# A change to a kernel

A Trainium2 kernel in Tile for eight cores. Each change is traced through the code before it is run; then its result is given, and at the end why.

## The inputs

From the reference program:

~~~python
D_MODEL = 2048
BATCH = 1
SEQ = 512
DEPTH = 1
D_MIX = D_MODEL
ATT_WIDTH = D_MIX // 2
ATT_HEADS = 16
ATT_HEAD_DIM = ATT_WIDTH // ATT_HEADS
DILATED_PATTERNS = ((128, 1), (512, 4), (2048, 16))
GLA_WIDTH = D_MIX - ATT_WIDTH
GLA_HEADS = 4
GLA_KEY_WIDTH = GLA_WIDTH // 2
GLA_DK = GLA_KEY_WIDTH // GLA_HEADS
GLA_DV = GLA_WIDTH // GLA_HEADS
GLA_GATE_RANK = 16
GLA_GATE_NORM = 16.0
GLA_CHUNK = 64
REL_BUCKETS = 32
REL_MAX_DIST = 1024
EPS = 1e-6
NEG_INF = -1e30
PROJ_SIZES = (ATT_WIDTH, ATT_WIDTH, ATT_WIDTH, ATT_WIDTH,
              GLA_KEY_WIDTH, GLA_KEY_WIDTH, GLA_WIDTH, GLA_WIDTH,
              GLA_GATE_RANK, GLA_GATE_RANK)
PROJ_COLS = int(sum(PROJ_SIZES))
PROJ_SPLITS = [int(s) for s in np.cumsum(PROJ_SIZES)[:-1]]
kernel_name = "hybrid_dilated_attn_gla_block"
_drawn_inputs = setup_float32
def setup_float32(seed: int = 0) -> dict:
    key = jax.random.key(0)
    ks = jax.random.split(key, 14)
    f32 = jnp.float32
    x = jax.random.normal(ks[0], (BATCH, SEQ, D_MODEL), f32)
    c = jax.random.normal(ks[1], (BATCH, D_MODEL), f32)
    w_cond = jax.random.normal(ks[2], (DEPTH, D_MODEL, 3 * D_MODEL), f32) * (0.5 * D_MODEL ** -0.5)
    b_cond = jax.random.normal(ks[3], (DEPTH, 3 * D_MODEL), f32) * 0.02
    w_in = jax.random.normal(ks[4], (DEPTH, D_MODEL, PROJ_COLS), f32) * (D_MODEL ** -0.5)
    gla_gate_up_fwd = jax.random.normal(ks[5], (DEPTH, GLA_GATE_RANK, GLA_KEY_WIDTH), f32) * (GLA_GATE_RANK ** -0.5)
    gla_gate_bias_fwd = jax.random.normal(ks[6], (DEPTH, GLA_KEY_WIDTH), f32) * 0.01
    gla_gate_up_bwd = jax.random.normal(ks[7], (DEPTH, GLA_GATE_RANK, GLA_KEY_WIDTH), f32) * (GLA_GATE_RANK ** -0.5)
    gla_gate_bias_bwd = jax.random.normal(ks[8], (DEPTH, GLA_KEY_WIDTH), f32) * 0.01
    gla_norm_gain = 1.0 + 0.02 * jax.random.normal(ks[9], (DEPTH, GLA_WIDTH), f32)
    rel_bias = jax.random.normal(ks[10], (REL_BUCKETS, ATT_HEADS), f32) * 0.5
    w_out = jax.random.normal(ks[11], (DEPTH, D_MIX, D_MODEL), f32) * (D_MIX ** -0.5)
    final_gain = 1.0 + 0.02 * jax.random.normal(ks[12], (D_MODEL,), f32)
    return {"x": x, "c": c, "w_cond": w_cond, "b_cond": b_cond, "w_in": w_in,
            "gla_gate_up_fwd": gla_gate_up_fwd, "gla_gate_bias_fwd": gla_gate_bias_fwd,
            "gla_gate_up_bwd": gla_gate_up_bwd, "gla_gate_bias_bwd": gla_gate_bias_bwd,
            "gla_norm_gain": gla_norm_gain, "rel_bias": rel_bias, "w_out": w_out,
            "final_gain": final_gain}
def setup_float32(seed=0):
    import zlib
    import numpy as np
    out = dict(_drawn_inputs(seed))
    spreads = {}
    factors = {'b_cond': 3.817,
     'gla_gate_up_fwd': 3.991,
     'gla_gate_bias_fwd': 49.709,
     'gla_gate_up_bwd': 3.325,
     'gla_gate_bias_bwd': 42.043,
     'gla_norm_gain': 29.018,
     'rel_bias': 5.499,
     'final_gain': 8.358}
    for name, (base, spread) in spreads.items():
        noise = np.random.default_rng([zlib.crc32(name.encode()), seed]).standard_normal(out[name].shape)
        drawn = base * np.exp(spread * noise) if base else spread * noise
        out[name] = __import__('jax').numpy.asarray(drawn.astype(out[name].dtype))
    for name, factor in factors.items():
        out[name] = (out[name] * factor).astype(out[name].dtype)
    return out
def setup_inputs():
    return {k: jnp.asarray(v).astype(jnp.bfloat16) for k, v in setup_float32(0).items()}
~~~

## The kernel

This version passes the check below.

~~~python
import numpy as np
import ml_dtypes
from concourse import mybir
import concourse.bass as bass
from concourse.libnrt import PhysicalAddress, get_dma_mask_from_physical, logical_to_physical_core_id
BF = mybir.dt.bfloat16
F32 = mybir.dt.float32
U16 = mybir.dt.uint16
ACT = mybir.ActivationFunctionType
ALU = mybir.AluOpType
GROUP = [list(range(8))]
EPS = 1e-6
def input_shard_spec():
    return {}
def _bucket(rel):
    n = np.abs(rel)
    large = 8 + (np.log(np.maximum(n, 1) / 8) / np.log(1024 / 8) * 8).astype(np.int32)
    large = np.minimum(large, 15)
    return np.where(rel > 0, 16, 0) + np.where(n < 8, n, large)
def _constants():
    delta = np.arange(1024) - 511
    bucket = _bucket(delta)
    onehot = np.zeros((32, 1024), np.float32)
    onehot[bucket, np.arange(1024)] = 1.0
    count = (np.abs(delta) <= 64).astype(np.int32)
    count += (delta % 4 == 0) & (np.abs(delta) <= 256)
    count += delta % 16 == 0
    logc = np.where(count > 0, np.log(np.maximum(count, 1)), -1e30).astype(np.float32)
    j = np.arange(128)[:, None]
    i = np.arange(128)[None, :]
    bf = ml_dtypes.bfloat16
    tri = np.stack([np.eye(128), np.eye(128)[::-1], j <= i, j >= i, (j - i) % 64 == 0], axis=1).astype(bf)
    return onehot.astype(bf), np.stack([logc, logc]), tri
def kernel(tc, ins, outs):
    nc = tc.nc
    onehot_d, logc_d, tri_d = [nc.inline_tensor(a, name=n) for a, n in zip(_constants(), ("onehot", "logc", "tri"))]
    fdram = nc.dram_tensor("fdram", [2, 1024], F32)
    x = ins["x"][0]
    wc = ins["w_cond"][0].rearrange("(p j) n -> p j n", j=16)
    wi = ins["w_in"][0].rearrange("(k p) n -> p k n", p=128)
    wo_d = ins["w_out"][0].rearrange("(k p) n -> p k n", p=128)
    out = outs[0][0]
    pid = nc.sync.partition_id()
    pidg = nc.gpsimd.partition_id()
    nc.scalar.preload_act_table_set("natural_log_exp_and_others")
    def after(a, b, kind=mybir.DependencyClass.Sync):
        tc.add_manual_dep(a.ins, b.ins.name, mybir.DependencyInfo(kind, mybir.DependencyReason.DATA), reason="pace")
    def order(a, b):
        after(a, b, mybir.DependencyClass.NoSync)
    with tc.sbuf_pool(name="sb", bufs=1) as sb, tc.psum_pool(name="ps", bufs=2) as ps:
        def T(shape, dt, name, bufs=1, tag=None):
            return sb.tile(shape, dt, name=name, bufs=bufs, tag=tag or name)
        def acc(shape, name):
            return ps.tile(shape, F32, name=name, tag="acc", bufs=4)
        def sps(shape, name):
            return ps.tile(shape, F32, name=name, tag="s", bufs=2)
        def trp(shape, name):
            return ps.tile(shape, BF, name=name, tag="tr", bufs=2)
        xab = [T([128, 2, 8, 2, 2, 64], BF, f"xab{i}", tag=f"xab{i}") for i in range(2)]
        mod = T([128, 8, 4], F32, "mod")
        wlrg = T([128, 8, 64], BF, "wlrg")
        ssg = T([128, 4], F32, "ssg")
        gvt = T([128, 4, 128], BF, "gvt")
        ggt = T([128, 4, 128], BF, "ggt")
        aall = [T([128, 8, 128], BF, f"aall{b}") for b in range(4)]
        zall = [T([128, 8, 130], F32, f"zall{b}") for b in range(4)]
        x1 = T([128, 1024], BF, "x1")
        nc.sync.dma_start(out=x1[:], in_=x[bass.ds(pid * 64, 64), :].rearrange("t (h f) -> h t f", h=2))
        tri = T([128, 5, 128], BF, "tri")
        nc.scalar.dma_start(out=tri[:], in_=tri_d[:, :, :])
        ident, flip = tri[:, 0, :], tri[:, 1, :]
        cT = T([128, 16], BF, "cT")
        nc.scalar.dma_start(out=cT[:], in_=ins["c"][0].rearrange("(p j) -> p j", j=16))
        onehot = T([32, 1024], BF, "onehot")
        nc.scalar.dma_start(out=onehot[:], in_=onehot_d[:, :])
        wlr = T([128, 64], BF, "wlr")
        wT1 = T([128, 16, 256], BF, "wT1")
        wlrp = T([128, 16, 128], BF, "wlrp")
        nc.gpsimd.memset(wlrp[:], 0.0)
        wcs = T([128, 16, 512], BF, "wcs", tag="big")
        for js in (slice(0, 4), slice(4, 8), slice(8, 12), slice(12, 14), slice(14, 16)):
            for lo, off in ((256, 0), (0, 2048)):
                nc.sync.dma_start(out=wcs[:, js, lo:lo + 256], in_=wc[:, js, bass.ds(pid * 256 + off, 256)])
        brow = T([1, 2, 256], BF, "brow")
        nc.gpsimd.dma_start(out=brow[:], in_=ins["b_cond"][0:1].rearrange("o (t n) -> o t n", t=3)[:, 0:2, bass.ds(pidg * 256, 256)])
        rel = T([32, 2], BF, "rel")
        nc.gpsimd.dma_start(out=rel[:], in_=ins["rel_bias"][:, bass.ds(pidg * 2, 2)])
        logc = []
        for hf in range(2):
            t = T([2, 512], F32, "logc", tag="g", bufs=2)
            nc.gpsimd.dma_start(out=t[:], in_=logc_d[:, hf * 512:(hf + 1) * 512])
            logc.append(t)
        nc.gpsimd.dma_start(out=wlr[:].rearrange("p (j n) -> p j n", j=2), in_=wi[:, bass.ds(pidg * 2, 2), 7168:7200])
        up = T([128, 2, 128], BF, "up")
        nc.vector.memset(up[:], 0.0)
        ones = T([1, 1], BF, "ones")
        nc.vector.memset(ones[:], 1.0)
        one128 = T([128, 128], BF, "one128")
        nc.vector.memset(one128[:], 1.0)
        zero4 = T([128, 4], BF, "zero4")
        nc.vector.memset(zero4[:], 0.0)
        nc.vector.memset(zero4[:, 0:2], 1.0)
        epst = T([128, 1], F32, "epst")
        nc.vector.memset(epst[:], EPS)
        lns = T([128, 1], F32, "lns")
        nc.vector.memset(lns[:], float(np.log(128.0 ** -0.5)))
        nhalf = T([128, 4], F32, "nhalf")
        nc.vector.memset(nhalf[:], -0.5)
        lrT = T([128, 512], BF, "lrT")
        aq = [T([128, 512], BF, f"aq{h}") for h in range(2)]
        lr1 = T([128, 64], BF, "lr1")
        nc.vector.memset(lr1[:], 0.0)
        nc.vector.memset(lr1[32:33, :], 1.0)
        pair = T([128, 128], F32, "pair")
        nc.vector.tensor_copy(pair[:], tri[:, 4, :])
        ce = T([128, 16], F32, "ce")
        nc.scalar.activation(ce[:], cT[:], ACT.Exp, scale=-1.0)
        nc.vector.tensor_scalar_add(ce[:], ce[:], 1.0)
        nc.vector.reciprocal(ce[:], ce[:])
        sc = T([128, 16], BF, "sc")
        nc.vector.tensor_mul(sc[:], ce[:], cT[:])
        sq = T([128, 1024], BF, "sq")
        ssx = T([128, 1], F32, "ssx")
        rx = T([128, 1], F32, "rx")
        nc.scalar.activation(sq[:], x1[:], ACT.Square, accum_out=ssx[:])
        pss = sps([128, 1], "pss")
        nc.tensor.matmul(pss[:], pair[:], ssx[:], start=True, stop=True)
        nc.scalar.activation(rx[:], pss[:], ACT.Ln, bias=epst[:], scale=1.0 / 2048)
        nc.scalar.activation(rx[:], rx[:], ACT.Exp, scale=-0.5)
        xn = T([128, 1024], BF, "xn")
        nc.vector.tensor_scalar(xn[:], x1[:], rx[:], None, ALU.mult)
        xT1 = [T([128, 4, 128], BF, f"xT1{i}") for i in range(2)]
        for i in range(2):
            tp = trp([128, 4, 128], "tp")
            for j in range(4):
                itp = nc.tensor.transpose(tp[:, j, :], xn[:, (4 * i + j) * 128:(4 * i + j + 1) * 128], ident)
            if i == 0:
                nc.vector.tensor_copy(xT1[i][:], tp[:])
            else:
                nc.scalar.copy(xT1[i][:], tp[:])
        gq = T([128, 512], BF, "gq")
        gk = T([128, 512], BF, "gk")
        gall = T([128, 8, 512], BF, "gall")
        shared = [t[:] for t in (*xab, mod, wlrg, lrT, gvt, ggt, gq, gk, ssg, gall, *aall, *zall)]
        with tc.collective(replica_groups=GROUP, shared_outs=shared, sems=22) as cc:
            sems = iter(cc.sems)
            def send(dst, srct):
                sem = next(sems)
                n = cc.remote_dma_broadcast_einops(dst, srct, remote_sem=sem, repeat="R p f -> S p R f")
                return lambda: cc.wait_inc(sem, n, acquire=[dst])
            def chip(arm):
                rank = arm.logical % 8
                return rank, [PhysicalAddress.from_phys(logical_to_physical_core_id(arm.logical - rank + r, 0)) for r in range(8)]
            def to(arm, pa):
                return dict(pid=pa.pnc, routing_id=pa.rid, dma_engine_mask=get_dma_mask_from_physical(arm.pa.phys, pa.phys))
            def arms():
                for arm in tc.SwitchCoreId([mybir.EngineType.Pool], n=128):
                    rank, pas = chip(arm)
                    def put(r, dst, src_, sem):
                        cc.remote_dma(dst, src_, remote_sem=sem, **to(arm, pas[r]))
                        return get_dma_mask_from_physical(arm.pa.phys, pas[r].phys).bit_count()
                    yield rank, pas, put
            def send_root(dst, srct):
                sem = next(sems)
                for rank, pas, put in arms():
                    put(0, dst[:, rank, :], srct, sem)
                    if rank == 0:
                        n = sum(get_dma_mask_from_physical(p.phys, pas[0].phys).bit_count() for p in pas)
                        cc.wait_inc(sem, n, acquire=[dst])
            rwlr = send(wlrg[:], wlr[:])
            def gather_x(i, q, k=None):
                if k is not None:
                    return send(xab[i][:, q, :, k].rearrange("p r b c -> p r (b c)"), xT1[i][:, 2 * q + k, :])
                return send(xab[i][:, q].rearrange("p r a b c -> p r (a b c)"), xT1[i][:, 2 * q:2 * q + 2, :].rearrange("p a b -> p (a b)"))
            rx = [gather_x(0, 0)]
            pm = sps([128, 4], "pm")
            order(nc.tensor.matmul(pm[:], ident, zero4[:], start=True, stop=False, skip_group_check=True), itp)
            bro = [brow[:, 1, 0:128], brow[:, 1, 128:256], brow[:, 0, 0:128], brow[:, 0, 128:256]]
            for n in range(4):
                nc.tensor.matmul(pm[:, n:n + 1], bro[n], ones[:], start=False, stop=False, skip_group_check=True)
            for j in range(16):
                for n in range(4):
                    ipm = nc.tensor.matmul(pm[:, n:n + 1], wcs[:, j, n * 128:(n + 1) * 128], sc[:, j:j + 1],
                                     start=False, stop=(j == 15 and n == 3), skip_group_check=True)
                if j == 7:
                    ipm7 = ipm
            mod1 = T([128, 4], F32, "mod1")
            modi = nc.vector.tensor_copy(mod1[:], pm[:])
            rmod = send(mod[:], mod1[:])
            rx.append(gather_x(0, 1))
            fss = []
            for hf in range(2):
                cols = slice(hf * 512, (hf + 1) * 512)
                pf = sps([2, 512], "pf")
                ipf = nc.tensor.matmul(pf[:], rel[:], onehot[:, cols], start=True, stop=True)
                order(ipf, ipm)
                fs = T([2, 512], F32, "fs", tag="sbt", bufs=2)
                ifs = nc.vector.tensor_add(fs[:], pf[:], logc[hf][:])
                order(ifs, modi)
                fss.append(fs)
                if hf == 0:
                    ifs0 = ifs
            rx.append(gather_x(1, 0))
            after(cc.last_trigger, ifs)
            for hf in range(2):
                order(nc.gpsimd.dma_start(out=fdram[:, hf * 512:(hf + 1) * 512], in_=fss[hf][:]), cc.last_trigger)
            gn = T([128, 1], BF, "gn")
            ign = nc.gpsimd.dma_start(out=gn[:], in_=ins["gla_norm_gain"][0, bass.ds(pidg * 128, 128)].unsqueeze(1))
            order(ign, cc.last_trigger)
            for k in range(2):
                rx.append(gather_x(1, 1, k))
                order(cc.last_trigger, ign)
            hcol = (pidg // 2) * 128
            order(nc.gpsimd.dma_start(out=up[0:16, 0, :], in_=ins["gla_gate_up_fwd"][0, :, bass.ds(hcol, 128)]), cc.last_trigger)
            order(nc.gpsimd.dma_start(out=up[16:32, 1, :], in_=ins["gla_gate_up_bwd"][0, :, bass.ds(hcol, 128)]), cc.last_trigger)
            order(nc.gpsimd.dma_start(out=up[32:33, 0, :], in_=ins["gla_gate_bias_fwd"][0:1, bass.ds(hcol, 128)]), cc.last_trigger)
            iup = nc.gpsimd.dma_start(out=up[32:33, 1, :], in_=ins["gla_gate_bias_bwd"][0:1, bass.ds(hcol, 128)])
            order(iup, cc.last_trigger)
            rwlr()
            rx[0]()
            rmod()
            for r in rx[1:]:
                r()
            def wload(name, off, gate=None):
                w = T([128, 16, 128], BF, name, tag="w", bufs=3)
                i = nc.sync.dma_start(out=w[:], in_=wi[:, :, bass.ds(off, 128)])
                if gate is not None:
                    after(i, gate)
                return w
            wi2 = ins["w_in"][0].rearrange("(h k p) n -> p h k n", p=128, h=2)
            wT1h = wT1[:].rearrange("p (h k) n -> p h k n", h=2)
            for lo, hi, gates in ((0, 2, (ipm7, modi)), (2, 4, (modi, modi)), (4, 8, (ifs0, ifs0))):
                for h in range(2):
                    i = nc.sync.dma_start(out=wT1h[:, h, lo:hi, 0:256], in_=wi2[:, h, lo:hi, bass.ds((pid // 2) * 256 + (pid % 2) * 1024 + 5120, 256)])
                    after(i, gates[h])
            w2 = T([128, 2, 16, 128], BF, "w2", tag="xab1")
            wav, wag = w2[:, 0], w2[:, 1]
            nc.scalar.copy(wlrp[:, :, 0:32], wlrg[:].rearrange("p r (j n) -> p (r j) n", j=2))
            KORDER = [q * 2 + h * 8 + k for q in range(3) for h in range(2) for k in range(2)] + [6, 14, 7, 15]
            hT = T([128, 16, 512], BF, "hT")
            for n, kt in enumerate(KORDER):
                src_ = xab[(kt % 8) // 4][:, (kt % 4) // 2, :, kt % 2, kt // 8, :]
                dst = hT[:, kt, :].rearrange("p (r t) -> p r t", r=8)
                s1, s2 = mod[:, kt // 2, kt % 2:kt % 2 + 1], mod[:, kt // 2, 2 + kt % 2:3 + kt % 2]
                if n in (2, 5, 8, 11):
                    nc.scalar.activation(dst, src_, ACT.Identity, bias=s2, scale=s1)
                else:
                    ihT = nc.vector.tensor_scalar(dst, src_, s1, s2, ALU.mult, ALU.add)
            wt = T([128, 512], BF, "wt")
            nc.vector.memset(wt[:], 0.0)
            for t in aq:
                order(nc.vector.memset(t[:], 0.0), ihT)
            wf = acc([128, 512], "wf")
            for n in range(3):
                iwf = nc.tensor.matmul(wf[:], wt[:, 0:128], wt[:], start=(n == 0), stop=(n == 2))
                order(iwf, ipf)
            pT1 = [acc([128, 256], "pT1") for _ in range(4)]
            plr = sps([128, 64], "plr")
            for n, kt in enumerate(KORDER):
                for b in range(4):
                    iT1 = nc.tensor.matmul(pT1[b][:], hT[:, kt, b * 128:(b + 1) * 128], wT1[:, kt, :], start=(n == 0), stop=(n == 15))
                    if n == 0 and b == 0:
                        order(iT1, iwf)
                    if n == 4 and b == 0:
                        iT4 = iT1
            hown = T([128, 16, 64], BF, "hown")
            hTh, hoh = [t[:].rearrange("p (h k) n -> p h k n", h=2) for t in (hT, hown)]
            for ks in (slice(0, 6), slice(6, 8)):
                order(nc.gpsimd.tensor_copy(hoh[:, :, ks, :], hTh[:, :, ks, bass.ds(pidg * 64, 64)]), iup)
            for n, kt in enumerate(KORDER):
                iplr = nc.tensor.matmul(plr[:], wlrp[:, kt, :], hown[:, kt, :], start=(n == 0), stop=(n == 15))
                if n == 0:
                    order(iplr, iT1)
            iT1 = iplr
            wg1 = T([128, 16, 128], BF, "wg1", tag="w", bufs=3)
            for q in range(2):
                for h in range(2):
                    ks = slice(8 * h + 4 * q, 8 * h + 4 * q + 4)
                    i = nc.sync.dma_start(out=wg1[:, ks, :], in_=wi[:, ks, bass.ds((pid % 2) * 512 + (pid // 2) * 128 + 4096, 128)])
                    after(i, iT4)
            K = tc.keep_in_program_order
            ev = T([128, 2, 4, 128], BF, "ev")
            ilr = K(nc.vector.tensor_copy(lr1[0:32, :], plr[0:32, :]))
            waq = T([128, 16, 128], BF, "waq", tag="w", bufs=3)
            for h, gate in ((0, ihT), (1, ilr)):
                for q in range(2):
                    ks = slice(8 * q + 4 * h, 8 * q + 4 * h + 4)
                    after(nc.sync.dma_start(out=waq[:, ks, :], in_=wi[:, ks, bass.ds(pid * 128, 128)]), gate)
            rlr = send(lrT[:].rearrange("p (r t) -> p r t", r=8), lr1[:])
            rlr()
            for b in range(4):
                iev = K(nc.scalar.copy(ev[:, :, b, :], pT1[b][:, 0:256].rearrange("p (s f) -> p s f", s=2)))
            wak = wload("wak", pid * 128 + 1024, iev)
            sv, sg = next(sems), next(sems)
            for rank, pas, put in arms():
                t, sem = (ggt, sg) if rank % 2 else (gvt, sv)
                for half in range(2):
                    put(rank - rank % 2 + half, t[:], ev[:, half], sem)
            cc.wait_inc(sv, 16, acquire=[gvt[:]])
            cc.wait_inc(sg, 16, acquire=[ggt[:]])
            def part(w, p, lo, hi, cols=slice(0, 512)):
                for n in range(lo, hi):
                    kt = KORDER[n]
                    i = K(nc.tensor.matmul(p[:], w[:, kt, :], hT[:, kt, cols], start=(n == 0), stop=(n == 15)))
                    if n == 0:
                        order(i, iT1)
            pg = sps([128, 512], "pg")
            part(wg1, pg, 0, 8)
            pzs = []
            for d in range(2):
                pz = acc([128, 512], "pz")
                K(nc.tensor.matmul(pz[:], up[:, d, :], lrT[:], start=True, stop=True))
                u = T([128, 512], F32, "u", bufs=2)
                K(nc.scalar.activation(u[:], pz[:], ACT.Abs))
                K(nc.scalar.activation(u[:], u[:], ACT.Exp, scale=-1.0))
                K(nc.scalar.activation(u[:], u[:], ACT.Ln, bias=1.0))
                pzs.append((pz, u))
            part(wg1, pg, 8, 16)
            gqk1 = T([128, 512], BF, "gqk1")
            igqk = K(nc.scalar.copy(gqk1[:], pg[:]))
            sq_sem, sk_sem = next(sems), next(sems)
            for rank, pas, put in arms():
                t, sem = (gk, sk_sem) if rank % 2 else (gq, sq_sem)
                for half in range(2):
                    put(rank - rank % 2 + half, t[:], gqk1[:], sem)
            cc.wait_inc(sq_sem, 16, acquire=[gq[:]])
            cc.wait_inc(sk_sem, 16, acquire=[gk[:]])
            M = T([128, 2, 896], F32, "M", tag="xab0")
            iM = K(nc.gpsimd.dma_start(out=M[:], in_=bass.AP(fdram, 0, [[1, 128], [1024, 2], [1, 896]])))
            after(iM, igqk)
            for t in zall:
                K(nc.gpsimd.memset(t[:], 0.0))
            for h, gate in ((0, iev), (1, igqk)):
                after(nc.sync.dma_start(out=w2[:, 0, 8 * h:8 * h + 8, :], in_=wi[:, 8 * h:8 * h + 8, bass.ds(pid * 128 + 2048, 128)]), gate)
            pq = acc([128, 512], "pq")
            part(waq, pq, 0, 16)
            fac = {}
            for d in range(2):
                pz, u = pzs[d]
                g = T([128, 512], F32, "g", bufs=2)
                K(nc.vector.scalar_tensor_tensor(g[:], pz[:], 0.0, u[:], ALU.min, ALU.subtract))
                cs = T([128, 513], F32, f"cs{d}")
                nc.vector.memset(cs[:, 0:1], 0.0)
                K(nc.vector.tensor_tensor_scan(cs[:, 1:513], g[:], g[:], 0.0, ALU.add, ALU.bypass))
                C = cs[:, 1:513] if d == 0 else cs[:, 0:512]
                m = T([128, 4], F32, f"m{d}")
                K(nc.vector.tensor_copy(m[:], cs[:, 64:512:128]))
                D = T([128, 4, 128], F32, "D", bufs=2)
                K(nc.vector.tensor_tensor(D[:], C.rearrange("p (c i) -> p c i", c=4), m[:].unsqueeze(2).to_broadcast([128, 4, 128]), ALU.subtract))
                sq_ = 1.0 / 16 if d == 0 else -1.0 / 16
                fq = T([128, 512], BF, f"fq{d}")
                fk = T([128, 512], BF, f"fk{d}")
                ifk = K(nc.scalar.activation(fk[:], D[:].rearrange("p c i -> p (c i)"), ACT.Exp, scale=-sq_))
                K(nc.scalar.activation(fq[:], D[:].rearrange("p c i -> p (c i)"), ACT.Exp, scale=sq_, bias=lns[:]))
                dm = T([128, 3], F32, f"dm{d}")
                K(nc.vector.tensor_tensor(dm[:], m[:, 1:4], m[:, 0:3], ALU.subtract))
                f = T([128, 3], F32, f"f{d}")
                ifac = K(nc.scalar.activation(f[:], dm[:], ACT.Exp, scale=1.0 / 16))
                if d == 0:
                    ifac0 = ifk
                fac[d] = (fq, fk, f)
            pqr = pq[:].rearrange("p (b t) -> p b t", b=4)[:, :, ::-1]
            iaq = K(nc.scalar.activation(aq[0][0:64, :].rearrange("p (b t) -> p b t", b=4), pqr[0:64], ACT.Copy, scale=0.125))
            wg = T([128, 16, 256], BF, "wg")
            after(nc.sync.dma_start(out=wg[:], in_=wc[:, :, bass.ds(pid * 256 + 4096, 256)]), ifac0)
            bg = T([128, 2], BF, "bg")
            for n in range(2):
                after(nc.sync.dma_start(out=bg[:, n:n + 1], in_=ins["b_cond"][0, bass.ds(pid * 256 + 4096 + n * 128, 128)].unsqueeze(1)), ifac0)
            pk = sps([128, 512], "pk")
            ak = T([128, 512], BF, "ak")
            wo = T([128, 16, 256], BF, "wo", tag="wT1")
            after(nc.sync.dma_start(out=wo[:, 8:16, :], in_=wo_d[:, 8:16, bass.ds(pid * 256, 256)]), iaq)
            for lo in (0, 8):
                after(nc.sync.dma_start(out=wag[:, lo:lo + 4, :], in_=wi[:, lo:lo + 4, bass.ds(pid * 128 + 3072, 128)]), iaq)
            big2 = T([128, 8192], BF, "big2", tag="big")
            PTall = big2[:, 0:4096].rearrange("p (u k t) -> p u k t", u=8, k=4)
            av = T([128, 4, 128], BF, "av")
            sag = T([128, 512], F32, "sag")
            sgg = T([128, 4, 128], F32, "sgg")
            sps_, dens, rds, PTs, Ps = {}, {}, {}, {}, {}
            def S(u):
                b, h = divmod(u, 2)
                sps_[u] = sps([128, 512], "s")
                K(nc.tensor.matmul(sps_[u][:], aq[h][:, b * 128:(b + 1) * 128], ak[:], start=True, stop=True))
            sbts = {}
            def Xv(u):
                b, h = divmod(u, 2)
                if h == 0:
                    dens[b] = T([128, 2], F32, "den", bufs=4)
                sbt = T([128, 512], F32, "sbt", bufs=2)
                nm = T([128, 1], F32, "nm", bufs=4)
                K(nc.vector.tensor_tensor_reduce(sbt[:], sps_[u][:], M[:, h, 384 - 128 * b:896 - 128 * b], -1.0, 3e38, ALU.add, ALU.min, accum_out=nm[:]))
                sbts[u] = sbt, nm
            def Xa(u):
                b, h = divmod(u, 2)
                sbt, nm = sbts[u]
                Ps[u] = T([128, 512], BF, "P", bufs=2)
                K(nc.scalar.activation(Ps[u][:], sbt[:], ACT.Exp, bias=nm[:], scale=-1.0, accum_out=dens[b][:, h:h + 1]))
            def X(u):
                Xv(u)
                Xa(u)
            def PTr(u, eng):
                b, h = divmod(u, 2)
                ptp = trp([128, 512], "ptp")
                for k in range(4):
                    K(nc.tensor.transpose(ptp[:, k * 128:(k + 1) * 128], Ps[u][:, k * 128:(k + 1) * 128], ident))
                PTs[u] = PTall[:, u]
                dst = PTs[u].rearrange("p a b -> p (a b)")
                K(nc.vector.tensor_copy(dst, ptp[:]) if eng == 0 else nc.scalar.copy(dst, ptp[:]))
                if h == 1:
                    rds[b] = T([128, 2], F32, "rd", bufs=4)
                    K(nc.vector.reciprocal(rds[b][:], dens[b][:]))
            def gate_tanh(p):
                th = T([128, 256], F32, "th", bufs=2)
                K(nc.scalar.activation(th[:], p[:], ACT.Tanh, scale=0.5))
                return th
            def gate_mul(p, th, dst):
                K(nc.vector.scalar_tensor_tensor(dst, th[:], 1.0, p[:], ALU.add, ALU.mult))
            pvs = {}
            def vproj(b, lo=0, hi=16):
                if lo == 0:
                    pvs[b] = acc([128, 128], "pT2")
                p = pvs[b]
                for n in range(lo, hi):
                    kt = KORDER[n]
                    K(nc.tensor.matmul(p[:], hT[:, kt, b * 128:(b + 1) * 128], wav[:, kt, :], start=(n == 0), stop=(n == 15)))
                if hi == 16:
                    K(nc.scalar.activation(av[:, b, :], p[:], ACT.Copy, scale=0.5))
            qts, atts, Ss, st1 = {}, {}, {}, {}
            kts = {}
            def gla_scale():
                for d in range(2):
                    kts[d] = T([128, 512], BF, f"kt{d}")
                    K(nc.vector.tensor_mul(kts[d][:], gk[:], fac[d][1][:]))
                for d in range(2):
                    qts[d] = T([128, 512], BF, f"qt{d}")
                    K(nc.vector.tensor_mul(qts[d][:], gq[:], fac[d][0][:]))
            def gla_kk(d):
                seq = [0, 1, 2] if d == 0 else [3, 2, 1]
                pt = trp([128, 4, 128], "pt")
                for c in seq:
                    K(nc.tensor.transpose(pt[:, c, :], kts[d][:, c * 128:(c + 1) * 128], ident))
                kk = T([128, 4, 128], BF, f"kk{d}")
                lo = min(seq)
                K(nc.scalar.copy(kk[:, lo:lo + 3, :], pt[:, lo:lo + 3, :]))
                st1[d] = (kk, seq)
            def gla_att(d):
                pa = acc([128, 4, 128], "pa")
                for c in range(4):
                    cc_ = slice(c * 128, (c + 1) * 128)
                    K(nc.tensor.matmul(pa[:, c, :], kts[d][:, cc_], qts[d][:, cc_], start=True, stop=True))
                atts[d] = T([128, 4, 128], BF, f"att{d}")
                K(nc.vector.scalar_tensor_tensor(atts[d][:], pa[:], 3e38, tri[:, 2 + d:3 + d, :].to_broadcast([128, 4, 128]), ALU.min, ALU.mult))
            pkvs = {}
            def gla_kv(d):
                kk, seq = st1[d]
                pkvs[d] = acc([128, 4, 128], "pkv")
                for c in seq:
                    K(nc.tensor.matmul(pkvs[d][:, c, :], kk[:, c, :], gvt[:, c, :], start=True, stop=True))
            def gla_states():
                for d in range(2):
                    Ss[d] = T([128, 4, 128], BF, f"S{d}")
                U = [None, None]
                for n in range(3):
                    for d in range(2):
                        (kk, seq), f, pkv = st1[d], fac[d][2], pkvs[d]
                        c = seq[n]
                        fi, tgt = (c, c + 1) if d == 0 else (c - 1, c - 1)
                        if n == 0:
                            Un = T([128, 128], F32, "U", bufs=4)
                            K(nc.vector.tensor_copy(Un[:], pkv[:, c, :]))
                        else:
                            cp = seq[n - 1]
                            fp = cp if d == 0 else cp - 1
                            Un = T([128, 128], F32, "U", bufs=4)
                            K(nc.vector.scalar_tensor_tensor(Un[:], U[d], f[:, fp:fp + 1], pkv[:, c, :], ALU.mult, ALU.add))
                        U[d] = Un[:]
                        K(nc.scalar.activation(Ss[d][:, tgt, :], U[d], ACT.Copy, scale=f[:, fi:fi + 1]))
            gla_scale()
            K(nc.vector.tensor_scalar(aq[1][64:128, :].rearrange("p (b t) -> p b t", b=4), pqr[64:128], 0.125, None, ALU.mult))
            part(wak, pk, 0, 9)
            gla_kk(0)
            gla_kk(1)
            gla_att(0)
            part(wak, pk, 9, 12)
            gla_att(1)
            dmt = T([128, 1], F32, "dmt")
            K(nc.scalar.activation(dmt[:], epst[:], ACT.Tanh))
            thg = T([128, 512], F32, "thg", tag="u", bufs=2)
            K(nc.scalar.activation(thg[:], ggt[:].rearrange("p b f -> p (b f)"), ACT.Tanh, scale=0.5))
            part(wak, pk, 12, 16)
            K(nc.scalar.copy(ak[:], pk[:]))
            gla_kv(0)
            gla_kv(1)
            gla_states()
            def gate_column():
                pgc = acc([128, 2], "pgc")
                K(nc.tensor.matmul(pgc[:], ident, zero4[:, 2:4], start=True, stop=False, skip_group_check=True))
                for j in range(16):
                    for n in range(2):
                        K(nc.tensor.matmul(pgc[:, n:n + 1], wg[:, j, n * 128:(n + 1) * 128], sc[:, j:j + 1],
                                           start=False, stop=(j == 15 and n == 1), skip_group_check=True))
                gc = T([128, 2], F32, "gc")
                K(nc.vector.tensor_tensor(gc[:], pgc[:], bg[:], ALU.add))
                gh = T([128, 4], BF, "gh")
                K(nc.vector.tensor_copy(gh[:, 0:2], gc[:]))
                K(nc.vector.tensor_tensor(gh[:, 2:4], gc[:], gh[:, 0:2], ALU.subtract))
                dg = T([128, 4, 128], BF, "dg")
                K(nc.vector.tensor_tensor(dg[:], tri[:, 0:1, :].to_broadcast([128, 4, 128]), gh[:].unsqueeze(2).to_broadcast([128, 4, 128]), ALU.mult))
                return dg
            def gate_rows(dg):
                pgate = acc([128, 256], "pgate")
                for i in range(2):
                    K(nc.tensor.matmul(pgate[:], one128[:], dg[:, 2 * i:2 * i + 2, :].rearrange("p a f -> p (a f)"), start=(i == 0), stop=(i == 1)))
                K(nc.scalar.copy(gate[:], pgate[:]))
            gate = T([128, 256], F32, "gate")
            def fold(eng, kts):
                for kt in kts:
                    K(eng.tensor_tensor(wo[:, kt, :], wo[:, kt, :], gate[:], ALU.mult))
            vproj(0)
            S(0)
            S(1)
            X(0)
            X(1)
            K(nc.vector.scalar_tensor_tensor(sgg[:].rearrange("p b f -> p (b f)"), thg[:], 1.0, ggt[:].rearrange("p b f -> p (b f)"), ALU.add, ALU.mult))
            vproj(1)
            o_ps = acc([128, 4, 128], "o_ps")
            for c in range(4):
                ops = [(atts[0][:, c, :], gvt[:, c, :]), (atts[1][:, c, :], gvt[:, c, :])]
                if c > 0:
                    ops.append((qts[0][:, c * 128:(c + 1) * 128], Ss[0][:, c, :]))
                if c < 3:
                    ops.append((qts[1][:, c * 128:(c + 1) * 128], Ss[1][:, c, :]))
                for n, (l, r) in enumerate(ops):
                    K(nc.tensor.matmul(o_ps[:, c, :], l, r, start=(n == 0), stop=(n == len(ops) - 1)))
            ssg1 = T([128, 4], F32, "ssg1")
            for c in range(4):
                junk = T([128, 128], BF, "junk", bufs=2)
                ijunk = K(nc.scalar.activation(junk[:], o_ps[:, c, :], ACT.Square, accum_out=ssg1[:, c:c + 1]))
            ss_sem = next(sems)
            for rank, pas, put in arms():
                put(rank ^ 1, ssg[:], ssg1[:], ss_sem)
            cc.wait_inc(ss_sem, 16, acquire=[ssg[:]])
            after(nc.sync.dma_start(out=wo[:, 0:8, :], in_=wo_d[:, 0:8, bass.ds(pid * 256, 256)]), ijunk)
            for lo in (4, 12):
                after(nc.sync.dma_start(out=wag[:, lo:lo + 4, :], in_=wi[:, lo:lo + 4, bass.ds(pid * 128 + 3072, 128)]), ijunk)
            xs = T([128, 4, 256], BF, "xs")
            after(nc.sync.dma_start(out=xs[:], in_=x.rearrange("(b p) d -> p b d", p=128)[:, :, bass.ds(pid * 256, 256)]), ijunk)
            fg = T([128, 256], BF, "fg")
            after(nc.sync.dma_start(out=fg[:], in_=ins["final_gain"][bass.ds(pid * 256, 256)].unsqueeze(0).to_broadcast([128, 256])), ijunk)
            S(2)
            X(2)
            dg = gate_column()
            PTr(0, 0)
            vproj(2)
            S(3)
            PTr(1, 0)
            gate_rows(dg)
            X(3)
            vg = T([128, 4], F32, "vg")
            K(nc.vector.tensor_tensor(vg[:], ssg[:], ssg1[:], ALU.add))
            K(nc.vector.tensor_scalar(vg[:], vg[:], 4.0 / 256, 4.0 * EPS, ALU.mult, ALU.add))
            rg = T([128, 4], F32, "rg")
            K(nc.gpsimd.tensor_tensor(rg[:], vg[:], nhalf[:], ALU.pow))
            fold(nc.gpsimd, range(8, 14))
            S(4)
            PTr(2, 1)
            X(4)
            vproj(3)
            S(5)
            PTr(3, 0)
            pag = [acc([128, 256], "pag") for _ in range(2)]
            part(wag, pag[0], 0, 6, slice(0, 256))
            gf = T([128, 4, 128], BF, "gf")
            for c in range(4):
                K(nc.vector.scalar_tensor_tensor(gf[:, c, :], o_ps[:, c, :], rg[:, c:c + 1], sgg[:, c, :], ALU.mult, ALU.mult))
            X(5)
            S(6)
            PTr(4, 1)
            part(wag, pag[0], 6, 8, slice(0, 256))
            ptg = trp([128, 512], "ptg")
            for c in range(4):
                K(nc.tensor.transpose(ptg[:, c * 128:(c + 1) * 128], gf[:, c, :], ident))
            gT = T([128, 512], BF, "gT")
            K(nc.vector.tensor_scalar(gT[:], ptg[:], gn[:], None, ALU.mult))
            wgall = send(gall[:], gT[:])
            K(cc.last_trigger)
            wgall()
            fold(nc.gpsimd, [14, 15, 0, 1, 2, 3])
            X(6)
            part(wag, pag[0], 8, 10, slice(0, 256))
            S(7)
            part(wag, pag[0], 10, 13, slice(0, 256))
            PTr(5, 0)
            part(wag, pag[0], 13, 16, slice(0, 256))
            Xv(7)
            th = gate_tanh(pag[0])
            Xa(7)
            gate_mul(pag[0], th, sag[:, 0:256])
            part(wag, pag[1], 0, 3, slice(256, 512))
            PTr(6, 1)
            def attn(b):
                a = T([128, 2, 64], BF, "a", bufs=2)
                oa = sps([128, 2, 64], "oa")
                for h in range(2):
                    for k in range(4):
                        K(nc.tensor.matmul(oa[:, h, :], PTs[2 * b + h][:, k, :], av[:, k, h * 64:h * 64 + 64], start=(k == 0), stop=(k == 3)))
                K(nc.vector.tensor_tensor(a[:], oa[:], rds[b][:].unsqueeze(2).to_broadcast([128, 2, 64]), ALU.mult))
                return a
            def attn_out(b, a):
                pta = sps([128, 128], "pta")
                K(nc.tensor.matmul(pta[:], a[:].rearrange("p h e -> p (h e)"), flip, start=True, stop=True))
                aT = T([128, 128], BF, "aT", bufs=2)
                K(nc.vector.tensor_tensor(aT[:], pta[:], sag[:, b * 128:(b + 1) * 128], ALU.mult))
                w = send(aall[b][:], aT[:])
                K(cc.last_trigger)
                w()
            a0 = attn(0)
            a1 = attn(1)
            part(wag, pag[1], 3, 8, slice(256, 512))
            PTr(7, 0)
            attn_out(0, a0)
            attn_out(1, a1)
            fold(nc.vector, range(4, 6))
            part(wag, pag[1], 8, 16, slice(256, 512))
            gate_mul(pag[1], gate_tanh(pag[1]), sag[:, 256:512])
            a2 = attn(2)
            a3 = attn(3)
            fold(nc.vector, range(6, 7))
            py = {}
            def y_g(b, h=0, halves=1):
                w = 256 // halves
                py.setdefault(b, [acc([128, w], "py") for _ in range(halves)])
                p, cols = py[b][h], slice(h * w, (h + 1) * w)
                for kt in range(8):
                    K(nc.tensor.matmul(p[:], gall[:, kt, b * 128:(b + 1) * 128], wo[:, 8 + kt, cols], start=(kt == 0), stop=False))
            zs = {}
            def y_a(b, h=0):
                halves = len(py[b])
                w = 256 // halves
                if h == 0:
                    zs[b] = T([128, 130], F32, "z", bufs=4)
                    if halves == 1:
                        nc.gpsimd.memset(zs[b][:, 129:130], 0.0)
                z, p = zs[b], py[b][h]
                cols = slice(h * w, (h + 1) * w)
                for kt in range(8):
                    K(nc.tensor.matmul(p[:], aall[b][:, kt, :], wo[:, kt, cols], start=False, stop=(kt == 7)))
                junk2 = T([128, 256], BF, "junk2", bufs=2)
                y = T([128, 256], F32, "y", bufs=2)
                K(nc.vector.tensor_tensor(y[:, 0:w], p[:], xs[:, b, cols], ALU.add))
                K(nc.vector.tensor_tensor(z[:, 0:128].bitcast(BF)[:, cols], y[:, 0:w], fg[:, cols], ALU.mult))
                isq = K(nc.scalar.activation(junk2[:, 0:w], y[:, 0:w], ACT.Square, accum_out=z[:, 128 + h:129 + h]))
                if h == halves - 1:
                    send_root(zall[b], z[:])
                return isq
            rrs, ots = {}, {}
            sts, rrs, ots = {}, {}, {}
            def total(b):
                sts[b] = T([128, 1], F32, "st", bufs=4)
                K(nc.vector.tensor_reduce(sts[b][:], zall[b][:, :, 128:130], axis=mybir.AxisListType.XY, op=ALU.add))
                rrs[b] = T([128, 1], F32, "rr", bufs=4)
                K(nc.scalar.activation(rrs[b][:], sts[b][:], ACT.Ln, bias=epst[:], scale=1.0 / 2048))
                K(nc.scalar.activation(rrs[b][:], rrs[b][:], ACT.Exp, scale=-0.5))
            def invert(b):
                ots[b] = T([128, 8, 256], BF, "ot", tag="w", bufs=3)[:]
            def rescale(b, lo, hi, eng=nc.vector, gate=None):
                src_, dst = zall[b][:, lo:hi, 0:128].bitcast(BF), ots[b][:, lo:hi, :]
                if eng is nc.vector:
                    K(eng.tensor_scalar(dst, src_, rrs[b][:], None, ALU.mult))
                elif eng is nc.gpsimd:
                    K(eng.tensor_tensor(dst, src_, rrs[b][:].unsqueeze(2).to_broadcast([128, hi - lo, 256]), ALU.mult))
                else:
                    K(eng.activation(dst, src_, ACT.Copy, scale=rrs[b][:]))
                i = nc.sync.dma_start(out=out[b * 128:(b + 1) * 128, lo * 256:hi * 256], in_=dst.rearrange("p a f -> p (a f)"))
                if gate is not None:
                    after(i, gate)
            K(nc.scalar.preload_act_table_set("natural_log_exp_and_others"))
            y_g(0)
            attn_out(2, a2)
            attn_out(3, a3)
            fold(nc.vector, range(7, 8))
            y_a(0)
            y_g(1)
            y_a(1)
            y_g(2)
            total(0)
            invert(0)
            rescale(0, 0, 4)
            rescale(0, 4, 6, nc.scalar)
            rescale(0, 6, 8, nc.gpsimd)
            y_a(2)
            total(1)
            y_g(3, 0, 2)
            y_a(3, 0)
            invert(1)
            rescale(1, 0, 2)
            y_g(3, 1, 2)
            y_a(3, 1)
            rescale(1, 2, 6)
            rescale(1, 6, 8, nc.scalar)
            total(2)
            invert(2)
            rescale(2, 0, 4)
            rescale(2, 6, 8, nc.scalar)
            total(3)
            rescale(2, 4, 6)
            invert(3)
            rescale(3, 0, 2)
            rescale(3, 6, 8, nc.scalar)
            rescale(3, 2, 6)
~~~

## The check

Each version is built for the chip and then run in the instruction-level simulator with its race detector on. The run must end, and the outputs must be finite and agree with the reference within bounds. A version can fail by a data race, a semaphore race, a deadlock, NaN or inf, wrong values, a read of memory that it has not written, or a refusal by the build. The simulator fills memory that was never written with NaN and refuses most reads of bytes that still belong to an earlier tile. Tile gives a tile its slot at its first write; tiles of one tag take their slots in the order in which the code first writes them, while other ready work may be reordered; a deadlock over slots is found when the kernel is built.

## Change 1, to the kernel above

~~~diff
--- before.py
+++ after.py
@@ -71,8 +71,9 @@
         ident, flip = tri[:, 0, :], tri[:, 1, :]
         cT = T([128, 16], BF, "cT")
         nc.scalar.dma_start(out=cT[:], in_=ins["c"][0].rearrange("(p j) -> p j", j=16))
-        onehot = T([32, 1024], BF, "onehot")
-        nc.scalar.dma_start(out=onehot[:], in_=onehot_d[:, :])
+        onehot = T([128, 1024], BF, "onehot")
+        nc.vector.memset(onehot[:], 0.0)
+        nc.scalar.dma_start(out=onehot[0:32, :], in_=onehot_d[:, :])
         wlr = T([128, 64], BF, "wlr")
         wT1 = T([128, 16, 256], BF, "wT1")
         wlrp = T([128, 16, 128], BF, "wlrp")
@@ -83,8 +84,9 @@
                 nc.sync.dma_start(out=wcs[:, js, lo:lo + 256], in_=wc[:, js, bass.ds(pid * 256 + off, 256)])
         brow = T([1, 2, 256], BF, "brow")
         nc.gpsimd.dma_start(out=brow[:], in_=ins["b_cond"][0:1].rearrange("o (t n) -> o t n", t=3)[:, 0:2, bass.ds(pidg * 256, 256)])
-        rel = T([32, 2], BF, "rel")
-        nc.gpsimd.dma_start(out=rel[:], in_=ins["rel_bias"][:, bass.ds(pidg * 2, 2)])
+        rel = T([128, 2], BF, "rel")
+        nc.vector.memset(rel[:], 0.0)
+        nc.gpsimd.dma_start(out=rel[0:32, :], in_=ins["rel_bias"][:, bass.ds(pidg * 2, 2)])
         logc = []
         for hf in range(2):
             t = T([2, 512], F32, "logc", tag="g", bufs=2)
@@ -173,7 +175,16 @@
                     return send(xab[i][:, q, :, k].rearrange("p r b c -> p r (b c)"), xT1[i][:, 2 * q + k, :])
                 return send(xab[i][:, q].rearrange("p r a b c -> p r (a b c)"), xT1[i][:, 2 * q:2 * q + 2, :].rearrange("p a b -> p (a b)"))
             rx = [gather_x(0, 0)]
+            wt = T([128, 512], BF, "wt")
+            nc.vector.memset(wt[:], 0.0)
+            wf = acc([128, 512], "wf")
+            def warm(n, prev):
+                for _ in range(n):
+                    i = nc.tensor.matmul(wf[:], wt[:, 0:128], wt[:], start=True, stop=True)
+                    order(i, prev)
+                return i
             pm = sps([128, 4], "pm")
+            iwf = None
             order(nc.tensor.matmul(pm[:], ident, zero4[:], start=True, stop=False, skip_group_check=True), itp)
             bro = [brow[:, 1, 0:128], brow[:, 1, 128:256], brow[:, 0, 0:128], brow[:, 0, 128:256]]
             for n in range(4):
@@ -182,6 +193,10 @@
                 for n in range(4):
                     ipm = nc.tensor.matmul(pm[:, n:n + 1], wcs[:, j, n * 128:(n + 1) * 128], sc[:, j:j + 1],
                                      start=False, stop=(j == 15 and n == 3), skip_group_check=True)
+                    if iwf is not None:
+                        order(ipm, iwf)
+                if j in (7, 11, 13):
+                    iwf = warm(2, ipm)
                 if j == 7:
                     ipm7 = ipm
             mod1 = T([128, 4], F32, "mod1")
@@ -246,14 +261,7 @@
                     nc.scalar.activation(dst, src_, ACT.Identity, bias=s2, scale=s1)
                 else:
                     ihT = nc.vector.tensor_scalar(dst, src_, s1, s2, ALU.mult, ALU.add)
-            wt = T([128, 512], BF, "wt")
-            nc.vector.memset(wt[:], 0.0)
-            for t in aq:
-                order(nc.vector.memset(t[:], 0.0), ihT)
-            wf = acc([128, 512], "wf")
-            for n in range(3):
-                iwf = nc.tensor.matmul(wf[:], wt[:, 0:128], wt[:], start=(n == 0), stop=(n == 2))
-                order(iwf, ipf)
+            iwf = warm(3, ipf)
             pT1 = [acc([128, 256], "pT1") for _ in range(4)]
             plr = sps([128, 64], "plr")
             for n, kt in enumerate(KORDER):
@@ -588,16 +596,15 @@
             wgall()
             fold(nc.gpsimd, [14, 15, 0, 1, 2, 3])
             X(6)
-            part(wag, pag[0], 8, 10, slice(0, 256))
+            part(wag, pag[0], 8, 13, slice(0, 256))
             S(7)
-            part(wag, pag[0], 10, 13, slice(0, 256))
+            part(wag, pag[0], 13, 16, slice(0, 256))
             PTr(5, 0)
-            part(wag, pag[0], 13, 16, slice(0, 256))
             Xv(7)
             th = gate_tanh(pag[0])
             Xa(7)
             gate_mul(pag[0], th, sag[:, 0:256])
-            part(wag, pag[1], 0, 3, slice(256, 512))
+            part(wag, pag[1], 0, 6, slice(256, 512))
             PTr(6, 1)
             def attn(b):
                 a = T([128, 2, 64], BF, "a", bufs=2)
@@ -617,12 +624,12 @@
                 w()
             a0 = attn(0)
             a1 = attn(1)
-            part(wag, pag[1], 3, 8, slice(256, 512))
+            part(wag, pag[1], 6, 9, slice(256, 512))
             PTr(7, 0)
             attn_out(0, a0)
             attn_out(1, a1)
             fold(nc.vector, range(4, 6))
-            part(wag, pag[1], 8, 16, slice(256, 512))
+            part(wag, pag[1], 9, 16, slice(256, 512))
             gate_mul(pag[1], gate_tanh(pag[1]), sag[:, 256:512])
             a2 = attn(2)
             a3 = attn(3)
~~~

### Trace

1. The diff, hunk by hunk.
 - `onehot` goes from [32,1024] to [128,1024], with a VectorE memset and a DMA into rows 0:32.
 - `rel` goes from [32,2] to [128,2], with the same memset-plus-DMA pattern.
 - `wt`, its memset, and `wf = acc(...)` (PSUM tag "acc", bufs=4) move up to just after `rx = [gather_x(0, 0)]`, with a new helper `warm(n, prev)`.
 - The `pm` loop gains `order(ipm, iwf)` and `warm(2, ipm)` at j = 7, 11, 13.
 - The block after the hT loop is deleted: the `wt` memset, the loop `for t in aq: order(nc.vector.memset(t[:], 0.0), ihT)`, the `wf` allocation and its three matmuls. `iwf = warm(3, ipf)` takes its place.
 - The `part(wag, ...)` splits are redrawn around S(7), PTr(5), PTr(6) and PTr(7).

2. `onehot` and `rel`. The reader is `nc.tensor.matmul(pf[:], rel[:], onehot[:, cols], start=True, stop=True)`, now with K=128. Rows 32:128 of both operands come from the memsets, and rows 0:32 from the DMAs. Each DMA overwrites bytes of the memset on the same tile, so the tracked write-after-write places it second. The added rows contribute 0·0. The free sizes remain 2048 and 4 bytes per partition, and a tile with fewer partitions already reserved those bytes on all of them, so space does not grow. The product is the same as before.

3. `wt` and `warm`. `wt` is written in full by `nc.vector.memset(wt[:], 0.0)` before any warm matmul. `wt[:, 0:128]` is a 128x128 stationary operand and `wt` a 512-column moving operand. The output of 512 fp32 is exactly one 2 KiB bank. The operands are legal for TensorE.

4. Can a warm matmul disturb the open `pm` accumulation? The Trainium skill's PSUM page says a `first_mm` matmul clears written bits over the whole bank times the quadrants it writes. `pm` is an "s" tile and `wf` an "acc" tile; each is padded to its own bank and both are live. The clears at j = 7, 11, 13 therefore stay in the bank of `wf`. `pm` keeps its bits from the opening `start=True` matmul of zeros.

5. Do the order edges form a cycle?
 - At j=0..7 `iwf` is None, so no edge is added.
 - After j=7, n=3, two warm matmuls depend on that `ipm`; the eight or more following `ipm` depend on the second of them.
 - j=11 and j=13 repeat this, and j=14, 15 depend on the last warm matmul.
 - `ipf` depends on the final `ipm`, and `warm(3, ipf)` depends on `ipf`.
 Every edge points backward in trace order, so no cycle arises.

6. The "acc" slots. `wf` holds one of four from its first write at j=7 until `warm(3, ipf)`. Then `pT1[0..2]` can take the three others and `pT1[3]` needs the slot of `wf`, whose last accessor is the third of those matmuls. `order(iT1, iwf)` puts the first pT1 matmul after it, and nothing later touches `wf`. The slot is freed without waiting on pT1, so there is no slot deadlock.

7. The redrawn parts.
 - `pag[0]`: 0–6, 6–8, 8–13, 13–16, which covers 0..15 once, with start at 0 and stop at 15.
 - `pag[1]`: 0–6, 6–9, 9–16, also complete.
 - `gate_tanh(pag[0])` is still after the 13–16 part, and the second gate after 9–16.
 - S(7) needs an "s" slot; with bufs=2 it takes the one of S(5), which `Xv(5)` read earlier in program order.
 - `Ps[7]` is written by `Xa(7)`, after PTr(5) has read `Ps[5]`, so the "P" pair is available.
 These moves close.

8. The deleted `aq` loop. What else writes `aq`? The declaration is `aq = [T([128, 512], BF, f"aq{h}") for h in range(2)]`, with no memset beside it; the nearby memset is of `lr1`. The remaining writers are two:
 - `aq[0][0:64, :]`, written by the ScalarE activation `iaq` with scale 0.125;
 - `aq[1][64:128, :]`, written by the VectorE `tensor_scalar(..., 0.125, None, ALU.mult)`.
 The added memsets are of `onehot`, `rel` and `wt`, none of `aq`. So `aq[0]` partitions 64:128 and `aq[1]` partitions 0:64 have no writer at all.

9. Are those halves read? S(u) issues `nc.tensor.matmul(sps_[u][:], aq[h][:, b * 128:(b + 1) * 128], ak[:], start=True, stop=True)`. The slice is over all partitions, so K=128. For u=0 (b=0, h=0) it reads `aq[0][0:128, 0:128]`, of which rows 64:128 are unwritten. For u=1 it reads `aq[1][:, 0:128]`, with rows 0:64 unwritten. u=4 and u=7 repeat this at columns 256:384 and 384:512. The deleted zeros were what kept the other head's 64 rows of `ak` out of the sum.

10. What do the bytes hold? Tags `aq0` and `aq1` each name a single tile with bufs=1 and no other tile shares the tag. No earlier tile of the tag owned those bytes, so the refusal of an earlier tile's data is not the expected route. Never-written memory holds NaN in the simulator. `ak` is fully written by `nc.scalar.copy(ak[:], pk[:])`, but NaN times any value is NaN, and even a zero in `ak` would not remove it. Each of the 512 score columns of each query row sums 64 NaN products, so all of `sps_[0]` is NaN.

11. Does anything mask it? `Xv(0)` adds `M` to the scores, scales the sum by -1.0 and stores `sbt`; a minimum reduction that starts from 3e38 goes into `nm`. Whatever the minimum does with NaN in `nm`, `sbt` carries the NaN-valued scores. `Xa(0)` takes `Exp` of them into `P` and the denominator `dens`. PTr and `attn` carry these into `aall`, then through `y_a` into `zall` and every output row. No mask or select lies between.

12. Weighing. The onehot padding, the warm matmuls, the slots and the part splits hold. The fault is the `aq` zeroing that left together with the warm-up block. It is certain on every schedule, since no instruction writes those half tiles. Its origin is an unwritten read, which could be reported under that name; with NaN fill of a partly written tile, the first visible sign should be NaN in the score matmul of S(0). The forecast is a failure with NaN on the way to the output.

Verdict before the run: it produces NaN or inf (chance of passing: 3 in 100).

### Result

The version read memory that it had not written, or went out of bounds.

~~~text
concourse.bass_interp.WorkerFailure: Worker process crashed during simulation: 1 (exit code 1), 3 (exit code 1), 4 (exit code 1), 5 (exit code 1), 7 (exit code 1)
Worker 1 raised RuntimeError: Attempt to read data for sbuf tensor aq0_170 (id: 41) accessed memory that's partially uninitialized
(The other workers' errors are in this exception's `raised`, and on stderr.)
~~~

## Trying a fix

Steps 8 and 9 found this fault. The message's `aq0_170` is the tile `aq[0]`, reported by worker 1 as partially uninitialized: only `aq[0][0:64, :]` has a writer. `aq[1]` has the same gap in its rows 0:64. The repair must supply the deleted zeros for both tiles, ahead of the writes of the scaled halves.

~~~diff
--- before.py
+++ after.py
@@ -262,4 +262,6 @@
                 else:
                     ihT = nc.vector.tensor_scalar(dst, src_, s1, s2, ALU.mult, ALU.add)
+            for t in aq:
+                order(nc.vector.memset(t[:], 0.0), ihT)
             iwf = warm(3, ipf)
             pT1 = [acc([128, 256], "pT1") for _ in range(4)]
~~~

The restored loop writes both `aq` tiles in full before `iaq` and the VectorE write of `aq[1][64:128, :]`, which overwrite only their own halves, so S(u) reads 64 zero rows and 64 written ones. No space is added, since both tiles exist already, and the edge to `ihT` points backward. The remaining risk is a second fault in the moved `wf` or the reordered parts that this one hid; steps 3 to 7 make that unlikely. Chance of passing: 90 in 100.

The patched version passed the check.

The run confirms that the two restored memsets close the fault on the simulator; no chip run was made. They cure it: the `aq` operand of S(u) again holds 64 rows of queries and 64 rows of zeros. The patch adds no order beyond that of the deleted loop. The padding, the warm matmuls and the redrawn `part` calls passed together, so none is proven alone.

## Why change 1 failed

The check can fail a version that reads memory it has not written, and the message reports such a read as partly uninitialized. A matmul reads every partition its operands name, so a tile filled on one half of its partitions but contracted over all of them needs a writer for the other half too. Before the change, the loop `for t in aq:` protected this read.

On a chip (not run) the scores would add 64 products of leftover SBUF bytes unless those were zero, so the code shows harm there too.

The trace in hindsight. Steps 8 and 9 decided it. Step 12 is false in "the first visible sign should be NaN in the score matmul of S(0)": the run was refused over an uninitialized read, and no NaN was reported. The spread of NaN in steps 10 and 11 therefore never showed, and the verdict named the wrong kind of failure. The patched version passes with only the memsets restored, which settles the doubts over `pm`, the warm matmuls, the order edges, the "acc" slots and the `part` splits for the simulator, taken together.

Step 4 is also false in "matmul of zeros": `nc.vector.memset(zero4[:, 0:2], 1.0)` makes the first two columns of `zero4` ones, so the opening matmul writes 1, 1, 0, 0 into each row of `pm`. Its conclusion about the bits does not depend on those values.

To carry over. When a change moves a block that mixes a warm-up with initialisation, list every write in the deleted lines and find its replacement wherever a later read still needs those bytes. Check in particular tiles that are later filled on half their partitions but contracted over all 128.
